# Compressed-branch probabilities in the sparse-attention task: transposition, high/low split and staging buffers moved one trip earlier in the head loop

A Trainium2 kernel in Tile, reviewed for correctness before it was run.

## The reference

~~~python
import math
import jax, jax.numpy as jnp
from jax import lax
import numpy as np
D_MODEL = 4096
BATCH = 1
SEQ = 256
DEPTH = 1
MIX_WIDTH = D_MODEL
ML_HEADS = 8
ML_DV = MIX_WIDTH // 2 // ML_HEADS
ML_DQK = ML_DV // 2
ML_WIDTH = ML_HEADS * ML_DV
ML_QK_WIDTH = ML_HEADS * ML_DQK
ML_CHUNK = 64
ML_CONV = 4
NSA_HEADS = 16
NSA_HD = (MIX_WIDTH - ML_WIDTH) // NSA_HEADS
NSA_GROUPS = 4
NSA_HPG = NSA_HEADS // NSA_GROUPS
NSA_WIDTH = NSA_HEADS * NSA_HD
NSA_KV_WIDTH = NSA_GROUPS * NSA_HD
CMP_STRIDE = 16
CMP_LEN = 2 * CMP_STRIDE
CMP_HIDDEN = 2 * NSA_HD
SEL_LEN = 64
SEL_TOPK = 16
SEL_QBLOCK = 64
WIN = 512
WIN_QBLOCK = 128
N_BRANCH = 3
REL_BUCKETS = 32
REL_MAX_DIST = 128
PLE_DIM = 256
EPS = 1e-6
NEG_INF = -1e30
FORCE_SCORE = 1e4
IN_SPLITS = (ML_QK_WIDTH, ML_QK_WIDTH, ML_WIDTH, ML_WIDTH, ML_WIDTH, ML_HEADS, ML_HEADS,
             NSA_WIDTH, NSA_KV_WIDTH, NSA_KV_WIDTH, NSA_KV_WIDTH, NSA_KV_WIDTH,
             NSA_KV_WIDTH, NSA_KV_WIDTH, NSA_HEADS * N_BRANCH, NSA_WIDTH)
IN_WIDTH = sum(IN_SPLITS)
kernel_name = 'hymba_mlstm_nsa_block'
def _split(u, widths):
    offs = np.cumsum(widths)[:-1].tolist()
    return jnp.split(u, offs, axis=-1)
def _rmsnorm(x, w):
    xf = x.astype(jnp.float32)
    y = xf * lax.rsqrt(jnp.mean(xf * xf, axis=-1, keepdims=True) + EPS)
    return (y * w.astype(jnp.float32)).astype(x.dtype)
def _causal_conv(x, w):
    K, S = w.shape[0], x.shape[1]
    xp = jnp.pad(x, ((0, 0), (K - 1, 0), (0, 0)))
    return sum(xp[:, j:j + S] * w[j] for j in range(K))
def _rel_bucket(dist):
    n = jnp.maximum(dist, 0)
    max_exact = REL_BUCKETS // 2
    nf = jnp.maximum(n, 1).astype(jnp.float32)
    large = max_exact + (jnp.log(nf / max_exact) / math.log(REL_MAX_DIST / max_exact)
                         * (REL_BUCKETS - max_exact)).astype(jnp.int32)
    large = jnp.minimum(large, REL_BUCKETS - 1)
    return jnp.where(n < max_exact, n, large)
def _masked_softmax(scores, mask):
    s = jnp.where(mask, scores, NEG_INF)
    return jnp.where(mask, jax.nn.softmax(s, axis=-1), 0.0)
def _mlstm(q, k, v, log_i, log_f):
    B, S, NH, _ = q.shape
    nc = S // ML_CHUNK
    def to_chunks(a):
        a = a.astype(jnp.float32).reshape((B, nc, ML_CHUNK) + a.shape[2:])
        return jnp.swapaxes(jnp.moveaxis(a, 1, 0), 2, 3)
    tril = jnp.tril(jnp.ones((ML_CHUNK, ML_CHUNK), dtype=bool))
    def step(carry, xs):
        C, n, m = carry
        qc, kc, vc, li, lf = xs
        b = jnp.cumsum(lf, axis=-1)
        D = jnp.where(tril, b[..., :, None] - b[..., None, :] + li[..., None, :], -jnp.inf)
        a = b + m[..., None]
        m_t = jnp.maximum(a, jnp.max(D, axis=-1))
        Dw = jnp.exp(D - m_t[..., None])
        inter = jnp.exp(a - m_t)
        sc = jnp.einsum('bhtd,bhsd->bhts', qc, kc) * Dw
        num = inter[..., None] * jnp.einsum('bhtd,bhdv->bhtv', qc, C) + jnp.einsum('bhts,bhsv->bhtv', sc, vc)
        den = inter * jnp.einsum('bhtd,bhd->bht', qc, n) + jnp.sum(sc, axis=-1)
        h = num / jnp.maximum(jnp.abs(den), jnp.exp(-m_t))[..., None]
        bL = b[..., -1]
        w = bL[..., None] - b + li
        m_new = jnp.maximum(bL + m, jnp.max(w, axis=-1))
        wk = jnp.exp(w - m_new[..., None])
        decay = jnp.exp(bL + m - m_new)
        C_new = decay[..., None, None] * C + jnp.einsum('bhs,bhsd,bhsv->bhdv', wk, kc, vc)
        n_new = decay[..., None] * n + jnp.einsum('bhs,bhsd->bhd', wk, kc)
        return (C_new, n_new, m_new), h
    init = (jnp.zeros((B, NH, ML_DQK, ML_DV), jnp.float32),
            jnp.zeros((B, NH, ML_DQK), jnp.float32),
            jnp.zeros((B, NH), jnp.float32))
    _, h = lax.scan(step, init, (to_chunks(q), to_chunks(k), to_chunks(v),
                                 to_chunks(log_i), to_chunks(log_f)))
    h = jnp.moveaxis(jnp.swapaxes(h, 2, 3), 0, 1)
    return h.reshape(B, S, NH, ML_DV)
def _compress(x, pe, w1, w2):
    B, S, G, hd = x.shape
    seg = x.reshape(B, S // CMP_STRIDE, CMP_STRIDE, G, hd)
    blk = jnp.concatenate([seg[:, :-1], seg[:, 1:]], axis=2) + pe[:, None, :]
    blk = jnp.moveaxis(blk, 2, 3).reshape(B, -1, G, CMP_LEN * hd)
    return jax.nn.silu(blk @ w1) @ w2
def _nsa(q, kc, vc, ks, vs, kwin, vwin, g, q_norm_w, k_norm_w,
         pe_k, pe_v, k_w1, k_w2, v_w1, v_w2, rel_bias):
    B, S = q.shape[:2]
    G, Hg, hd = NSA_GROUPS, NSA_HPG, NSA_HD
    scale = hd ** -0.5
    t = jnp.arange(S)
    qg = _rmsnorm(q.reshape(B, S, G, Hg, hd), q_norm_w)
    kcmp = _rmsnorm(_compress(kc.reshape(B, S, G, hd), pe_k, k_w1, k_w2), k_norm_w[0])
    vcmp = _compress(vc.reshape(B, S, G, hd), pe_v, v_w1, v_w2)
    n_cmp = S // CMP_STRIDE - 1
    cmp_start = jnp.arange(n_cmp) * CMP_STRIDE
    dist_c = t[:, None] - (cmp_start + CMP_LEN - 1)[None, :]
    bias_c = rel_bias[_rel_bucket(dist_c)].reshape(S, n_cmp, G, Hg).transpose(2, 3, 0, 1)
    sc = jnp.einsum('bsghd,bcgd->bghsc', qg, kcmp).astype(jnp.float32) * scale + bias_c.astype(jnp.float32)
    p_c = _masked_softmax(sc, dist_c >= 0)
    o_c = jnp.einsum('bghsc,bcgd->bsghd', p_c.astype(vcmp.dtype), vcmp)
    n_sel = S // SEL_LEN
    sel_start = jnp.arange(n_sel) * SEL_LEN
    overlap = ((cmp_start[:, None] < sel_start[None, :] + SEL_LEN)
               & (cmp_start[:, None] + CMP_LEN > sel_start[None, :])).astype(jnp.float32)
    imp = jnp.einsum('bghsc,cn->bgsn', p_c, overlap)
    cur = (t // SEL_LEN)[:, None]
    blk_i = jnp.arange(n_sel)[None, :]
    forced = (blk_i == 0) | (blk_i == cur) | (blk_i == cur - 1)
    imp = jnp.where(forced, FORCE_SCORE, imp)
    imp = jnp.where(blk_i > cur, NEG_INF, imp)
    k_top = min(SEL_TOPK, n_sel)
    _, idx = lax.top_k(imp, k_top)
    ks_b = _rmsnorm(ks.reshape(B, n_sel, SEL_LEN, G, hd), k_norm_w[1]).transpose(0, 3, 1, 2, 4)
    vs_b = vs.reshape(B, n_sel, SEL_LEN, G, hd).transpose(0, 3, 1, 2, 4)
    nqb = S // SEL_QBLOCK
    q_blocks = jnp.moveaxis(qg.reshape(B, nqb, SEL_QBLOCK, G, Hg, hd), 1, 0)
    idx_blocks = idx.reshape(B, G, nqb, SEL_QBLOCK, k_top).transpose(2, 0, 1, 3, 4)
    t_blocks = t.reshape(nqb, SEL_QBLOCK)
    tbl = rel_bias.reshape(REL_BUCKETS, G, Hg).transpose(1, 0, 2)
    bi = jnp.arange(B)[:, None, None, None]
    gi = jnp.arange(G)[None, :, None, None]
    n_keys = k_top * SEL_LEN
    def sel_block(args):
        qb, ib, tb = args
        kg = ks_b[bi, gi, ib].reshape(B, G, SEL_QBLOCK, n_keys, hd)
        vg = vs_b[bi, gi, ib].reshape(B, G, SEL_QBLOCK, n_keys, hd)
        pos = (ib[..., None] * SEL_LEN + jnp.arange(SEL_LEN)).reshape(B, G, SEL_QBLOCK, n_keys)
        dist = tb[:, None] - pos
        bias = jnp.moveaxis(tbl[gi, _rel_bucket(dist)], -1, 2)
        s = jnp.einsum('bqghd,bgqkd->bghqk', qb, kg).astype(jnp.float32) * scale + bias.astype(jnp.float32)
        pr = _masked_softmax(s, (dist >= 0)[:, :, None])
        return jnp.einsum('bghqk,bgqkd->bqghd', pr.astype(vg.dtype), vg)
    o_s = lax.map(sel_block, (q_blocks, idx_blocks, t_blocks))
    o_s = jnp.moveaxis(o_s, 0, 1).reshape(B, S, G, Hg, hd)
    nwb = S // WIN_QBLOCK
    n_back = WIN // WIN_QBLOCK
    def band(a):
        ap = jnp.pad(a, ((0, 0), (WIN, 0), (0, 0), (0, 0))).reshape(B, nwb + n_back, WIN_QBLOCK, G, hd)
        return jnp.concatenate([ap[:, j:j + nwb] for j in range(n_back + 1)], axis=2)
    kwb = band(_rmsnorm(kwin.reshape(B, S, G, hd), k_norm_w[2]))
    vwb = band(vwin.reshape(B, S, G, hd))
    qw = qg.reshape(B, nwb, WIN_QBLOCK, G, Hg, hd)
    kw_len = (n_back + 1) * WIN_QBLOCK
    qi = jnp.arange(WIN_QBLOCK)
    ki = jnp.arange(kw_len)
    dist_w = qi[:, None] + WIN - ki[None, :]
    k_abs = jnp.arange(nwb)[:, None, None] * WIN_QBLOCK - WIN + ki[None, None, :]
    mask_w = (dist_w >= 0) & (dist_w < WIN) & (k_abs >= 0)
    bias_w = rel_bias[_rel_bucket(dist_w)].reshape(WIN_QBLOCK, kw_len, G, Hg).transpose(2, 3, 0, 1)
    s = jnp.einsum('bnqghd,bnkgd->bnghqk', qw, kwb).astype(jnp.float32) * scale + bias_w.astype(jnp.float32)
    pr = _masked_softmax(s, mask_w[None, :, None, None])
    o_w = jnp.einsum('bnghqk,bnkgd->bnqghd', pr.astype(vwb.dtype), vwb).reshape(B, S, G, Hg, hd)
    gs = jax.nn.sigmoid(g.reshape(B, S, G, Hg, N_BRANCH))
    o = gs[..., 0:1] * o_c + gs[..., 1:2] * o_s + gs[..., 2:3] * o_w
    return o.reshape(B, S, NSA_WIDTH)
def setup_inputs(seed: int = 0) -> dict:
    key = jax.random.key(seed)
    ks = jax.random.split(key, 20)
    L = DEPTH
    def nrm(k, shape, s):
        return s * jax.random.normal(k, shape, jnp.float32)
    return {
        'x': nrm(ks[0], (BATCH, SEQ, D_MODEL), 1.0),
        'p': nrm(ks[1], (DEPTH, BATCH, SEQ, PLE_DIM), 1.0),
        'norm_w': 1.0 + nrm(ks[2], (L, D_MODEL), 0.05),
        'w_in': nrm(ks[3], (L, D_MODEL, IN_WIDTH), D_MODEL ** -0.5),
        'ml_conv_w': nrm(ks[4], (L, ML_CONV, 2 * ML_QK_WIDTH), ML_CONV ** -0.5),
        'ml_i_bias': nrm(ks[5], (L, ML_HEADS), 0.1),
        'ml_f_bias': 3.0 + nrm(ks[6], (L, ML_HEADS), 0.5),
        'ml_head_norm_w': 1.0 + nrm(ks[7], (L, ML_HEADS, ML_DV), 0.05),
        'nsa_q_norm_w': 1.0 + nrm(ks[8], (L, NSA_HD), 0.05),
        'nsa_k_norm_w': 1.0 + nrm(ks[9], (L, N_BRANCH, NSA_HD), 0.05),
        'cmp_pe_k': nrm(ks[10], (L, CMP_LEN, NSA_HD), 0.1),
        'cmp_pe_v': nrm(ks[11], (L, CMP_LEN, NSA_HD), 0.1),
        'cmp_k_w1': nrm(ks[12], (L, CMP_LEN * NSA_HD, CMP_HIDDEN), (CMP_LEN * NSA_HD) ** -0.5),
        'cmp_k_w2': nrm(ks[13], (L, CMP_HIDDEN, NSA_HD), CMP_HIDDEN ** -0.5),
        'cmp_v_w1': nrm(ks[14], (L, CMP_LEN * NSA_HD, CMP_HIDDEN), (CMP_LEN * NSA_HD) ** -0.5),
        'cmp_v_w2': nrm(ks[15], (L, CMP_HIDDEN, NSA_HD), CMP_HIDDEN ** -0.5),
        'rel_bias': nrm(ks[16], (REL_BUCKETS, NSA_HEADS), 0.5),
        'w_out': nrm(ks[17], (L, MIX_WIDTH, D_MODEL), MIX_WIDTH ** -0.5),
        'ple_proj': nrm(ks[18], (L, PLE_DIM, D_MODEL), PLE_DIM ** -0.5),
        'ple_gate': nrm(ks[19], (L, D_MODEL, D_MODEL), D_MODEL ** -0.5),
    }
def reference(x, p, norm_w, w_in, ml_conv_w, ml_i_bias, ml_f_bias, ml_head_norm_w,
              nsa_q_norm_w, nsa_k_norm_w, cmp_pe_k, cmp_pe_v, cmp_k_w1, cmp_k_w2,
              cmp_v_w1, cmp_v_w2, rel_bias, w_out, ple_proj, ple_gate):
    B, S, _ = x.shape
    for layer in range(DEPTH):
        h = _rmsnorm(x, norm_w[layer])
        u = h @ w_in[layer]
        (ml_q, ml_k, ml_v, ml_o, ml_z, ml_i, ml_f,
         ns_q, ns_kc, ns_vc, ns_ks, ns_vs, ns_kw, ns_vw, ns_g, ns_z) = _split(u, IN_SPLITS)
        qk = jax.nn.silu(_causal_conv(jnp.concatenate([ml_q, ml_k], axis=-1), ml_conv_w[layer]))
        mq, mk = jnp.split(qk, 2, axis=-1)
        mq = mq.reshape(B, S, ML_HEADS, ML_DQK)
        mk = mk.reshape(B, S, ML_HEADS, ML_DQK) * (ML_DQK ** -0.5)
        mv = ml_v.reshape(B, S, ML_HEADS, ML_DV)
        log_i = (ml_i + ml_i_bias[layer]).astype(jnp.float32)
        log_f = jax.nn.log_sigmoid((ml_f + ml_f_bias[layer]).astype(jnp.float32))
        hm = _rmsnorm(_mlstm(mq, mk, mv, log_i, log_f).astype(x.dtype), ml_head_norm_w[layer])
        y_ml = hm.reshape(B, S, ML_WIDTH) * jax.nn.sigmoid(ml_o) * jax.nn.silu(ml_z)
        y_ns = _nsa(ns_q, ns_kc, ns_vc, ns_ks, ns_vs, ns_kw, ns_vw, ns_g,
                    nsa_q_norm_w[layer], nsa_k_norm_w[layer], cmp_pe_k[layer], cmp_pe_v[layer],
                    cmp_k_w1[layer], cmp_k_w2[layer], cmp_v_w1[layer], cmp_v_w2[layer],
                    rel_bias) * jax.nn.silu(ns_z)
        x = x + jnp.concatenate([y_ml, y_ns], axis=-1) @ w_out[layer]
        x = x + jax.nn.sigmoid(x @ ple_gate[layer]) * (p[layer] @ ple_proj[layer])
    return x
_drawn_inputs = setup_inputs
def setup_inputs(seed=0):
    import zlib
    import numpy as np
    out = dict(_drawn_inputs(seed))
    spreads = {}
    factors = {'ml_i_bias': 64.0,
     'ml_head_norm_w': 5.669,
     'nsa_q_norm_w': 8.0,
     'nsa_k_norm_w': 8.0,
     'cmp_pe_k': 8.0,
     'cmp_pe_v': 5.381,
     'rel_bias': 6.063}
    for name, (base, spread) in spreads.items():
        noise = np.random.default_rng([zlib.crc32(name.encode()), seed]).standard_normal(out[name].shape)
        drawn = base * np.exp(spread * noise) if base else spread * noise
        out[name] = __import__('jax').numpy.asarray(drawn.astype(out[name].dtype))
    for name, factor in factors.items():
        out[name] = (out[name] * factor).astype(out[name].dtype)
    return out
~~~

## The kernel before

This version passed the check below.

Parts that the change does not touch are left out, as marked.

~~~python
from collections import deque
from contextlib import ExitStack
import numpy as np
import concourse.bass as bass
import concourse.tile as tile
from concourse import mybir
from concourse._compat import with_exitstack
from concourse.masks import make_identity
F32 = mybir.dt.float32
F32R = mybir.dt.float32r
AF = mybir.ActivationFunctionType
OP = mybir.AluOpType
AX = mybir.AxisListType
S = 256
D = 4096
EPS = 1e-6
NEG = -1e30
NCMP = 15
HD = 128
COLS = {"kc": 10256, "vc": 10768, "ks": 11280, "vs": 11792, "kw": 12304, "vw": 12816}
COLS.update({f"nq{i}": 8208 + 512 * i for i in range(4)})
COLS.update({f"mq{i}": 512 * i for i in range(2)})
COLS.update({f"mk{i}": 1024 + 512 * i for i in range(2)})
COLS.update({f"mv{i}": 2048 + 512 * i for i in range(4)})
GATES = [("nz", 0), ("nz", 1), ("mz", 0), ("mo", 0), ("mz", 1), ("mo", 1)]
GATE0 = {"nz": 13376, "mz": 6144, "mo": 4096}
EARLY = {-9: ("vs", "vw"), -8: ("mv0", "mv1"), -7: ("ks", "kw")}
ORDER = ["kc", "vc", "small", -9, -8, -7,
         "nq0", "nq1", "nq2", "nq3", "mq0", "mk0", "mq1", "mk1", "mv2", "mv3"]
WIDE = [n for n in ORDER if n != "small" and n not in EARLY]
LOOK = 3
XN = (16, 19, 22, 25)
RAWB = 6
HALVES = slice(0, 256), slice(256, 512)
# ... lines 35 to 38 left out
MIXED = (3, 5, 7, 9, 11, 13)
LATE = (7, 9, 11)
MORE = 1
# ... lines 42 to 47 left out
PROJ = [("p", 0), ("p", 1)]
FULL = _plan((0,), (3, 5, 7, (9, 11), 13, 1), (2, 4, 6, 8, 10, 12), (14, 15))
SIX = _plan((0, 1), MIXED, (2, 4, 6, 8, 10, 12), (14, 15))
TWICE = (3, (5, 7), 9, 11, (13, 1))
SHIFT = _plan((0,), TWICE, (2, 4, 6, 8, 10), (12, 14, 15))
PLANS = {g: FULL for g in (-5, -4, -3, -2, 1, 2)}
PLANS[-9] = PLANS[-7] = SIX
PLANS[-8] = _plan((0, 1, 2, 3, 4, 5), (7, 9, 11, 13), (6, 8, 10, 12), (14, 15))
CMP_AT = range(2, 12, 3)
# ... lines 57 to 66 left out
def hymba_block(ctx: ExitStack, tc: tile.TileContext, a, out: bass.AP):
    nc = tc.nc
    MM = nc.tensor.matmul
    cp = ctx.enter_context(tc.tile_pool(name="consts", bufs=1))
    sm_ = ctx.enter_context(tc.tile_pool(name="smalls", bufs=1))
    wk = ctx.enter_context(tc.tile_pool(name="work", bufs=1))
    psp = ctx.enter_context(tc.tile_pool(name="psum", bufs=1, space=bass.MemoryType.PSUM))
    drp = ctx.enter_context(tc.tile_pool(name="dram", bufs=1, space=bass.MemoryType.DRAM))
    ctx.enter_context(tc.manual_schedule())
    def bank(bset, i, shape):
        if bset:
            return side(i, shape)
        return psp.tile(shape, F32, tag=f"mm{i // 2}", name=f"mm{i // 2}", bufs=2)
    def side(i, shape):
        return psp.tile(shape, F32, tag=f"sd{i}", name=f"sd{i}")
    def utile(shape):
        return wk.tile(shape, F32, tag="u", name="u", bufs=3)
    def sqtile(shape):
        return wk.tile(shape, F32, tag="sq", name="sq")
    def stile(shape):
        return wk.tile(shape, F32, tag="s", name="s", bufs=3)
    def pttile(shape):
        return wk.tile(shape, F32, tag="pt", name="pt", bufs=2)
    def small(shape, tag, bufs=2):
        return sm_.tile(shape, F32, tag=tag, name=tag, bufs=bufs)
    tables = deque()
    def const(name, shape):
        t = cp.tile(shape, F32, name=name + "_c")
        tables.append(lambda: nc.sync.dma_start(t, a[name]))
        return t
    pad = sm_.tile([128, 16], F32, name="pad")
    nw = cp.tile([128, 32], F32, name="nw")
# ... lines 99 to 102 left out
    oh = wk.tile([33, 912], F32R, tag="sq", name="oh")
# ... lines 104 to 106 left out
    nc.scalar.activation(pad[:, 0:1], warm[:, 1:2], AF.Copy)
    wps = side(3, [128, 512])
    for n in (512, 512, 128):
        MM(wps[:, 0:n], warm[:, 128:256], warm[:, 0:n], start=True, stop=True)
    idn = cp.tile([128, 128], F32, name="idn")
    make_identity(nc, idn)
    epst = cp.tile([128, 1], F32, name="epst")
# ... lines 114 to 123 left out
    w2 = wk.tile([128, 4, 128], F32, tag="w2", name="w2")
    tables.append(lambda: nc.sync.dma_start(w2, a["w2"]))
    rt = cp.tile([128, 2], F32, name="rt")
    cw = cp.tile([128, 3], F32, name="cw")
    biasc = cp.tile([128, 23, 16], F32, name="biasc")
    nc.gpsimd.memset(biasc[:, 15:23], NEG)
    gi = cp.tile([128, 2, 64], F32, name="gi")
    sg = cp.tile([128, 2, 48], F32, name="sg")
    kct = cp.tile([128, 4, 32], F32, name="kct")
    nc.gpsimd.memset(kct, 0.0)
    hmask = cp.tile([128, 4], F32, name="hmask")
# ... lines 135 to 137 left out
    mrow = cp.tile([8, 256], F32, name="mrow")
    gt = cp.tile([128, 3, 8], F32, name="gt")
    em = cp.tile([128, 2, 8], F32, name="em")
    hss = cp.tile([128, 2, 8], F32, name="hss")
    rr = cp.tile([128, 2, 8], F32, name="rr")
    mrow_d = drp.tile([8, 256], F32, name="mrow_d")
    rext_d = drp.tile([16, 384], F32, name="rext_d")
# ... lines 145 to 188 left out
    relr = oh[:, 864:896]
    p0 = side(0, [16, 384])
    p1 = side(1, [128, 15, 32])
    def split_rel():
        nc.vector.tensor_copy(relr[:, 0:16], rel33)
        nc.vector.tensor_sub(relr[:, 16:32], rel33, relr[:, 0:16])
    def bias_products():
        for i in range(2):
            MM(p0, relr[:, 16 * i:16 * i + 16], oh[:, 0:384], start=(i == 0), stop=(i == 1))
        for c in range(15):
            i0 = 384 + 128 - 16 * c - 31 + 255
            MM(p1[:, c, :], oh[:, i0:i0 + 128], relr, start=True, stop=True)
    def t_tables():
        rext = stile([16, 384])
# ... lines 203 to 213 left out
    def transposed(u, t):
        p = side(t, [128, 4, 128])
        for i in range(4):
            nc.tensor.transpose(p[:, i, :], u[:, t, i * 128:(i + 1) * 128], idn)
        return p
    held = {}
    def t_c(ps, flag, kv):
# ... lines 221 to 223 left out
        ct = wk.tile([128, 4, 256], F32, tag="qt", name="ct", bufs=2)
        held[f"c{kv}"] = ct
        pp = [transposed(u, 0), transposed(u, 1)]
        yield
        nc.scalar.activation(ct[:, :, 0:128], pp[0], AF.Copy)
        nc.vector.tensor_copy(ct[:, :, 128:256], pp[1])
        done.add(f"tc{kv}")
        yield
    xq = [None] * 4
    def t_xp():
        for q in range(4):
            if q % 2 == 0:
                held["xq"] = wk.tile([128, 2, 8, 120], F32, tag=f"nat{q // 2}", name="xq")
# ... lines 237 to 258 left out
    def t_small(st):
        while "own-9" not in done:
            yield
        p = side(0, [128, 2, 64])
        for t in range(2):
            MM(p[:, t, :], st[:, t * 128:(t + 1) * 128], fold, start=True, stop=True)
        yield
        for t in range(2):
# ... lines 267 to 269 left out
        yield
        p = side(0, [8, 2, 256])
        for t in range(2):
            for k in range(2):
# ... lines 274 to 303 left out
        yield
        p = side(1, [128, 5, 8])
        for i, src in enumerate((li[:, 0:128], gx, li[:, 128:256], ft[:, 0:128], ft[:, 128:256])):
            nc.tensor.transpose(p[:, i, :], src, idn[0:8, 0:8])
# ... lines 308 to 325 left out
    def t_k(u, br):
        if br == 0:
            for i, n in enumerate(("kh", "kl")):
                held[n] = wk.tile([128, 4, 2, 256], F32R, tag=f"nat{i}", name=n)
        kh, kl = held["kh"], held["kl"]
        yield from normed(u)
        pp = [transposed(u, 0), transposed(u, 1)]
        yield
        c = cw[:, br + 1:br + 2]
        for t in range(2):
            r = slice(t * 128, (t + 1) * 128)
            nc.scalar.activation(kh[:, :, br, r], pp[t], AF.Copy, scale=c)
            nc.vector.scalar_tensor_tensor(kl[:, :, br, r], pp[t], c, kh[:, :, br, r], op0=OP.mult, op1=OP.subtract)
        yield
    def t_cmp1(ps):
# ... lines 341 to 346 left out
    def t_cmp2():
        hs = held["hs"]
        hp = wk.tile([128, 2, 4, 128], F32, tag="qt", name="hp", bufs=2)
        nc.gpsimd.memset(hp, 0.0)
        yield
        pp = [side(2, [128, 2, 60]), side(3, [128, 2, 60])]
        for kv in range(2):
            r = slice(64 * kv, 64 * kv + 60)
            for c in range(2):
                nc.tensor.transpose(pp[kv][:, c, :], hs[r, c * 128:(c + 1) * 128], idn[r, r])
        yield
        hk = stile([128, 2, 60])
        nc.vector.tensor_copy(hk, pp[0])
        for h in range(4):
            for c in range(2):
                nc.vector.tensor_copy(hp[:, c, :, 32 * h:32 * h + NCMP],
                                      pp[1][:, c, :].rearrange("p (g b) -> p g b", b=NCMP))
            if h % 2:
                yield
        pk = side(2, [60, 128])
        pv = side(3, [128, 4, 128])
        for c in range(2):
            MM(pk, hk[:, c, :], w2[:, c, :], start=(c == 0), stop=(c == 1))
        for g in range(4):
            for c in range(2):
                MM(pv[:, g, :], hp[:, c, g, :], w2[:, 2 + c, :], start=(c == 0), stop=(c == 1))
        yield
        ss = small([128, 1], "ss1")
        kn = stile([60, 128])
        nc.scalar.activation(kn, pk, AF.Square, accum_out=ss[0:60])
        vh, vl = held["vcmp"] = [wk.tile([128, 4, 128], F32R, tag=tag, name=n)
                                 for n, tag in (("vh", "vcmp"), ("vl", "w2"))]
        nc.scalar.activation(vh, pv, AF.Copy)
        nc.vector.tensor_sub(vl, pv, vh)
        yield
        rsqrt(ss[0:60], ss[0:60], HD)
        kn = stile([60, 128])
        nc.scalar.activation(kn, pk, AF.Copy, scale=ss[0:60, 0:1])
        yield
        p = side(3, [128, 60])
        nc.tensor.transpose(p, kn, idn[0:60, 0:60])
        yield
        nc.vector.tensor_scalar(kct[:, :, 0:NCMP], p.rearrange("p (g b) -> p g b", b=NCMP), cw[:, 0:1], None, op0=OP.mult)
        done.add("cmp")
        yield
    unread = deque()
    def t_evac(ps, flag):
        held[flag] = evac_u(ps, flag)
        unread.append(flag)
        yield
    def t_norm(flag, g):
        while g and f"bd{g - 1}" not in done:
            yield
        yield from normed(held[flag])
        done.add(f"n{flag}")
    def t_nq(flag, g):
        while f"n{flag}" not in done:
            yield
        u = held.pop(flag)
        pp = [transposed(u, 0), transposed(u, 1)]
        unread.remove(flag)
        yield
        qh, ql = (wk.tile([128, 4, 256], F32R, tag="qt", name=n, bufs=2) for n in ("qh", "ql"))
        qt = sqtile([128, 4, 256])
        for t in range(2):
            r = slice(t * 128, (t + 1) * 128)
            nc.scalar.activation(qh[:, :, r], pp[t], AF.Copy)
            nc.vector.tensor_sub(ql[:, :, r], pp[t], qh[:, :, r])
        yield
        nc.scalar.activation(qt[:, :, 0:128], pp[0], AF.Copy)
        nc.vector.tensor_copy(qt[:, :, 128:256], pp[1])
        tb = {}
        def load_tb(h):
            tb[h] = wk.tile([128, 256], F32, tag="tb", name="tb", bufs=4)
            nc.gpsimd.dma_start(tb[h], bass.AP(tensor=rext_d.tensor,
                                               offset=rext_d.offset + (4 * g + h) * 384 + 1,
                                               ap=[[1, 128], [1, 256]]))
        for h in range(2):
            load_tb(h)
        yield
        while "cmp" not in done:
            yield
        pt_ = side(1, [128, 256])
        for h in range(4):
            MM(pt_[32 * h:32 * h + 32], kct[:, g, :], qt[:, h, :], start=True, stop=True)
        yield
        ct = stile([128, 256])
        nc.scalar.activation(ct, pt_, AF.Copy)
        yield
        pc = side(2, [128, 2, 4, 32])
        for t in range(2):
            nc.tensor.transpose(pc[:, t].rearrange("p h c -> p (h c)"), ct[:, t * 128:(t + 1) * 128], idn)
        bd = wk.tile([128, 2, 4, 128], F32R, tag="sq", name="bd")
        sc = small([128, 8, 32], "sc", 1)
        nc.gpsimd.memset(sc, 0.0)
        scv = sc[:, :, 0:NCMP]
        yield
        for t in range(2):
            nc.vector.tensor_tensor(scv[:, 4 * t:4 * t + 4], pc[:, t, :, 0:NCMP],
                                    biasc[:, 8 - 8 * t:23 - 8 * t, 4 * g:4 * g + 4].rearrange("p c h -> p h c"), op=OP.add)
        m8 = small([128, 8], "mx8")
        nc.vector.tensor_reduce(m8, scv, axis=AX.X, op=OP.max)
        nc.vector.tensor_tensor(scv, scv, m8[:, :, None].to_broadcast([128, 8, NCMP]), op=OP.subtract)
        sg4 = sg.rearrange("p t (h b) -> p t h b", b=3)
        def cmp_exp():
            nc.scalar.activation(scv, scv, AF.Exp)
        def cmp_scale():
            sm = small([128, 8], "sm8")
            nc.vector.tensor_reduce(sm, scv, axis=AX.X, op=OP.add)
            nc.vector.reciprocal(sm, sm)
            nc.vector.tensor_tensor(sm.rearrange("p (t h) -> p t h", t=2), sm.rearrange("p (t h) -> p t h", t=2),
                                    sg4[:, :, 4 * g:4 * g + 4, 0], op=OP.mult)
            nc.vector.tensor_tensor(scv, scv, sm[:, :, None].to_broadcast([128, 8, NCMP]), op=OP.mult)
            for t in range(2):
                nc.vector.tensor_tensor(scv[:, 4 * t:4 * t + 4], scv[:, 4 * t:4 * t + 4],
                                        mask01[:, t, None, :].to_broadcast([128, 4, NCMP]), op=OP.mult)
            vh, vl = held["vcmp"]
            for h in range(4):
                nc.scalar.activation(bd[:, 0, h, :], vh[:, g, :], AF.Copy, scale=hmask[:, h:h + 1])
            nc.vector.tensor_tensor(bd[:, 1], vl[:, g, None, :].to_broadcast([128, 4, 128]),
                                    hmask[:, :, None].to_broadcast([128, 4, 128]), op=OP.mult)
        def cmp_trans(pp):
            for t in range(2):
                nc.tensor.transpose(pp[:, t, :], sc[:, 4 * t:4 * t + 4, :].rearrange("p h c -> p (h c)"), idn)
        def cmp_values(pct):
            for t in range(2):
                for i, j in ((0, 0), (1, 0), (0, 1)):
                    MM(o[t].rearrange("p h d -> p (h d)"), pct[:, i, t, :], bd[:, j].rearrange("p h d -> p (h d)"),
                       start=(i, j) == (0, 0), stop=False)
        o = [side(2, [128, 4, 128]), side(3, [128, 4, 128])]
        kh, kl, v = held["kh"], held["kl"], held["v"]
        units = [(h, t) for h in range(4) for t in range(2)]
        sb, mx, sums, ptb, psd = {}, {}, {}, {}, {}
        def scores(i):
            h, t = units[i]
            n = 128 * (t + 1)
            psd[i] = side(0, [128, n, 2])
            r = slice(t * 128, (t + 1) * 128)
            k2, kl2 = (m[:, g, :, 0:n].rearrange("p b s -> p s b") for m in (kh, kl))
            MM(psd[i], qh[:, h, r], k2, start=True, stop=False)
            MM(psd[i], ql[:, h, r], k2, start=False, stop=False)
            MM(psd[i], qh[:, h, r], kl2, start=False, stop=True)
            if t == 0 and h + 2 < 4:
                load_tb(h + 2)
        def bias_max(i):
            h, t = units[i]
            n = 128 * (t + 1)
            sb[i] = stile([128, 2, n])
            bias = tb[h][:, n - 1::-1] if n == 256 else tb[h][:, 127::-1]
            nc.vector.tensor_tensor(sb[i], psd[i].rearrange("p s b -> p b s"), bias[:, None, :].to_broadcast([128, 2, n]), op=OP.add)
            mx[i] = small([128, 2], "mx2", 3)
            nc.vector.tensor_reduce(mx[i], sb[i], axis=AX.X, op=OP.max, negate=True)
        def expo(i):
            sums[i] = small([128, 2], "sm2", 3)
            for b in range(2):
                nc.scalar.activation(sb[i][:, b], sb[i][:, b], AF.Exp, bias=mx[i][:, b:b + 1],
                                     accum_out=sums[i][:, b:b + 1])
        def coef(i):
            h, t = units[i]
            nc.vector.reciprocal(sums[i], sums[i])
            nc.vector.tensor_mul(sums[i], sums[i], sg4[:, t, 4 * g + h, 1:3])
        def scale(i):
            for b in range(2):
                nc.scalar.activation(sb[i][:, b], sb[i][:, b], AF.Copy, scale=sums[i][:, b:b + 1])
        def trans(i):
            h, t = units[i]
            if i:
                psd[i] = side(1, [128, 2, t + 1, 128])
            else:
                tp = side(1, [128, 4, 128])
                psd[0] = tp[:, 0:2].rearrange("p b (s q) -> p b s q", s=1)
                tp = tp[:, 2:4]
                cmp_trans(tp)
                psd["c"] = tp
            for b in range(2):
                for s in range(t + 1):
                    nc.tensor.transpose(psd[i][:, b, s, :], sb[i][:, b, s * 128:(s + 1) * 128], idn)
        def copy_pt(i):
            h, t = units[i]
            ptb[i] = pttile([128, 2, t + 1, 128])
            nc.vector.tensor_copy(ptb[i], psd[i])
        def pv(i):
            h, t = units[i]
            for b in range(2):
                for s in range(t + 1):
                    MM(o[t][:, h, :], ptb[i][:, b, s, :], v[:, s, b, g * 128:(g + 1) * 128],
                       start=False, stop=(i == 6 + t and b == 1 and s == t))
        def at(f, i):
            if 0 <= i < 8:
                f(i)
        for i in range(12):
            at(scores, i)
            if i == 4:
                cmp_values(pct)
            at(trans, i - 3)
            at(pv, i - 4)
            at(bias_max, i)
            if i == 0:
                cmp_exp()
            elif i == 1:
                cmp_scale()
            elif i == 3:
                pct = wk.tile([128, 2, 2, 128], F32R, tag="pt", name="pct", bufs=2)
                nc.scalar.activation(pct[:, 0], psd["c"], AF.Copy)
                nc.vector.tensor_sub(pct[:, 1], psd["c"], pct[:, 0])
            elif i == 4:
                done.add(f"bd{g}")
            at(copy_pt, i - 3)
            at(expo, i)
            if i < 8:
                behind.append(lambda i=i: (coef(i), scale(i)))
            yield
        if g % 2 == 0:
            nat[2 + g // 2] = wk.tile([128, 2, 1024], F32, tag=f"nat{2 + g // 2}", name=f"y{2 + g // 2}")
        y = nat[2 + g // 2]
        for t in range(2):
            nc.scalar.activation(y[:, t, (g % 2) * 512:(g % 2) * 512 + 512], o[t].rearrange("p h d -> p (h d)"), AF.Copy)
        done.add(f"nq{g}")
        yield
    def t_mqk(flag, k, j):
        u = held.pop(flag)
        pp = [transposed(u, 0), transposed(u, 1)]
        unread.remove(flag)
        c = utile([128, 4, 264])
        nc.gpsimd.memset(c[:, :, 0:3], 0.0)
        yield
        nc.scalar.activation(c[:, :, 3:131], pp[0], AF.Copy)
        nc.vector.tensor_copy(c[:, :, 131:259], pp[1])
        yield
        acc = sqtile([128, 4, 256])
        for h in range(4):
            w = cwt[:, 8 * k + 4 * j + h]
            nc.vector.tensor_scalar(acc[:, h], c[:, h, 0:256], w[:, 0:1], None, op0=OP.mult)
            for i in range(1, 4):
                nc.vector.scalar_tensor_tensor(acc[:, h], c[:, h, i:i + 256], w[:, i:i + 1], acc[:, h],
                                               op0=OP.mult, op1=OP.add)
            yield
        r = wk.tile([128, 4, 256], F32, tag="qt", name="mqk", bufs=2)
        nc.scalar.activation(r, acc, AF.Silu)
        held[f"m{k}"] = r
        yield
    def new_mv(i):
        mv = wk.tile([128, 2080], F32, tag="ab"[i], name="mv")
        held[f"mv{i}"] = mv[:, 0:2056].rearrange("p (t h d) -> p t h d", t=2, h=4)
        nc.gpsimd.memset(held[f"mv{i}"][:, :, :, 256:257], 1.0)
    def t_mv(ps, flag, j):
        if j == 2:
            new_mv(1)
        for t in range(2):
            scaled(held["mv1"][:, t, 2 * (j % 2):2 * (j % 2) + 2, 0:256],
                   ps[t].rearrange("p (h d) -> p h d", d=256), t, t == 0)
        done.add(flag)
        yield
    def t_mlstm(j):
        while j and "ev_mv2" not in done:
            yield
        q, k, v = held["m0"], held["m1"], held[f"mv{j}"]
        mbs = {}
        def load_m(hl):
            mbs[hl] = wk.tile([128, 2, 128], F32, tag="tb", name="mb", bufs=4)
            nc.gpsimd.dma_start(mbs[hl], bass.AP(tensor=mrow_d.tensor, offset=mrow_d.offset + (4 * j + hl) * 256,
                                                 ap=[[0, 128], [1, 256]]))
        for hl in range(2):
            load_m(hl)
        y = nat[j] = wk.tile([128, 2, 1024], F32, tag=f"nat{j}", name=f"y{j}")
        yield
        st = [{} for _ in range(4)]
        def scores(hl):
            ps = st[hl]["ps"] = side(hl % 2, [128, 3, 128])
            MM(ps[:, 0:2, :].rearrange("p a b -> p (a b)"), k[:, hl, 0:128], q[:, hl, :], start=True, stop=True)
            MM(ps[:, 2, :], k[:, hl, 128:256], q[:, hl, 128:256], start=True, stop=True)
        def decay(hl):
            h, mb = 4 * j + hl, mbs.pop(hl)
            if hl + 2 < 4:
                load_m(hl + 2)
            w = st[hl]["w"] = stile([128, 3, 128])
            tm = st[hl]["tm"] = stile([128, 2, 128])
            nc.vector.tensor_tensor(tm, mb, future[:, None, :].to_broadcast([128, 2, 128]), op=OP.add)
            nc.scalar.activation(w[:, 1], mb[:, 1], AF.Exp, bias=gt[:, 1, h:h + 1], scale=-1.0)
        def decay2(hl):
            h, w, tm = 4 * j + hl, st[hl]["w"], st[hl]["tm"]
            nc.scalar.activation(w[:, 0], tm[:, 0], AF.Exp, bias=gt[:, 0, h:h + 1], scale=-1.0)
            nc.scalar.activation(w[:, 2], tm[:, 1], AF.Exp, bias=gt[:, 2, h:h + 1], scale=-1.0)
        def weigh(hl):
            sc = st[hl]["sc"] = pttile([128, 3, 128])
            nc.vector.scalar_tensor_tensor(sc, st[hl]["ps"], 128 ** -0.5, st[hl]["w"], op0=OP.mult, op1=OP.mult)
        def values(hl):
            sc = st[hl]["sc"]
            n = st[hl]["n"] = [side(2, [128, 257]), side(3, [128, 257])]
            MM(n[0], sc[:, 0], v[:, 0, hl, :], start=True, stop=True)
            MM(n[1], sc[:, 1], v[:, 0, hl, :], start=True, stop=False)
            MM(n[1], sc[:, 2], v[:, 1, hl, :], start=False, stop=True)
        def normal(hl):
            h, n = 4 * j + hl, st[hl]["n"]
            dn = small([128, 2], "dn")
            for t in range(2):
                den = n[t][:, 256:257]
                d = dn[:, t:t + 1]
                nc.vector.tensor_tensor(d, den, em[:, t, h:h + 1], op=OP.max)
                nc.vector.scalar_tensor_tensor(d, den, -1.0, d, op0=OP.mult, op1=OP.max)
# ... lines 647 to 665 left out
    def new_stat(c):
        sh[c] = wk.tile([128, 4, 256], F32R, tag=f"sh{c}", name=f"sh{c}")
        sl[c] = wk.tile([128, 4, 256], F32R, tag=f"sl{c}", name=f"sl{c}")
    cb = {}
    def mixed_tiles(kp, tag="b"):
        if tag == "e":
            if kp in (3, 7, 11):
                held["cb"] = wk.tile([128, 2, 2, 4, 128], F32R, tag={3: "a", 7: "nat2", 11: "nat3"}[kp], name="cb")
            t = held["cb"][:, int(kp in (5, 9, 13))]
            return t[:, 0], t[:, 1]
        if tag == "t":
            return [[wk.tile([128, 2, 128], F32R, tag="tb", name="cb", bufs=4) for _ in range(2)] for _ in range(2)]
        if kp == MORE:
            t = wk.tile([128, 2, 4, 128], F32R, tag="a" if tag == "b" else "b", name="cb")
        elif kp in (3, 5):
            t = wk.tile([128, 2, 4, 128], F32R, tag="qt", name="cb", bufs=2)
        elif kp == 7:
            t = wk.tile([128, 2, 4, 128], F32R, tag="sq", name="cb")
        elif kp == 13:
            return [wk.tile([128, 4, 128], F32R, tag="pt", name="cb", bufs=2) for _ in range(2)]
        else:
            if kp == 9:
                held["cb"] = wk.tile([128, 2, 2, 4, 128], F32R, tag=tag, name="cb")
# ... lines 689 to 717 left out
    def t_stat(chunks, weighted, bset=1, pace=2, pause=0):
        def chunk(c, col0, gate, flag):
            src, o = nat[col0 // 1024], col0 % 1024
            scales = col0 // 128 in weighted
            pp = [bank(bset, 2 * (c % 2) + half, [128, 2, 256]) for half in range(2)]
            for i in range(4):
                for t in range(2):
                    k = o + i * 128
                    nc.tensor.transpose(pp[i // 2][:, i % 2, t * 128:(t + 1) * 128], src[:, t, k:k + 128], idn)
            yield
            new_stat(c)
            f = {}
            for half in range(2):
                p, hs = pp[half], slice(2 * half, 2 * half + 2)
                w = [hnw[:, col0 // 128 + 2 * half + i:col0 // 128 + 2 * half + i + 1] for i in range(2)] if scales else None
                if 2 * c + half in MIXED or flag in (f"y{MORE // 2}", f"r{MORE // 2}") and half == MORE % 2:
# ... lines 734 to 748 left out
            for half in range(2):
                p, hs = pp[half], slice(2 * half, 2 * half + 2)
                if scales and half in f:
                    nc.vector.tensor_sub(sl[c][:, hs].rearrange("p k t -> p (k t)"),
                                         f[half].rearrange("p a t -> p (a t)"),
                                         sh[c][:, hs].rearrange("p k t -> p (k t)"))
                elif scales:
                    for i in range(2):
                        k = col0 // 128 + 2 * half + i
# ... lines 758 to 799 left out
    def wide_group(name, w, stat_flag, post, marks=None):
# ... lines 801 to 804 left out
        def start():
            if prev:
                require(prev)
            box["ps"] = [psp.tile([128, 512], F32, tag=f"mm{t}", name=f"mm{t}", bufs=2) for t in range(2)]
        for u in range(16):
            def mm(hi, lo, u=u):
                for j in range(2):
                    c, k = divmod(2 * u + j, 4)
                    first, last = (u == 0 and j == 0), (u == 15 and j == 1)
                    for s, m, st in ((sh, hi, first), (sl, hi, False)):
                        for t in range(2):
                            MM(box["ps"][t], s[c][:, k, t * 128:(t + 1) * 128], stream(m, j), start=st, stop=False)
                    for t in range(2):
                        MM(box["ps"][t], sh[c][:, k, t * 128:(t + 1) * 128], stream(lo, j), start=False, stop=last)
            def pre(u=u):
                if u == 0:
# ... lines 821 to 844 left out
    def p1_post(name):
        kind, i = name[:2], name[2:]
        i = int(i) if i.isdigit() else 0
        def post(ps, flag):
            if name == "kc":
                add(t_c(ps, flag, 0))
                urgent.append(t_mix((3, 5), "e", "e"))
            elif name == "vc":
                add(t_c(ps, flag, 1), t_xp())
            elif kind == "nq":
                evac(ps, flag)
                third.append(t_norm(flag, i))
                add(t_nq(flag, i))
            elif kind in ("mq", "mk"):
                evac(ps, flag)
                add(t_mqk(flag, int(kind == "mk"), i))
                if name == "mk0":
                    add(t_mlstm(0))
                if name == "mk1":
                    third.append(t_late())
                    add(t_mix(LATE[:1], "x"), t_mlstm(1))
            elif kind == "mv":
                if i == 2:
                    require("nq3")
# ... lines 869 to 872 left out
    def small_group():
# ... lines 874 to 881 left out
        def pre():
            require(prev)
            box["ps"] = [psp.tile([128, 512], F32, tag=f"mm{t}", name=f"mm{t}", bufs=2) for t in range(2)]
        for u in range(4):
            def mm(hi, lo, u=u):
                for j in range(8):
                    c, k = divmod(8 * u + j, 4)
                    MM(box["ps"][0][:, 0:256], hi[:, j], sh[c][:, k], start=(u == 0 and j == 0), stop=False)
                    MM(box["ps"][0][:, 0:256], hi[:, j], sl[c][:, k], start=False, stop=(u == 3 and j == 7))
            gemm_unit(a["w_small"][u], mm, pre if u == 0 else None,
                      post if u == 3 else None, kind="narrow")
    cbox = {}
    def cmp_unit(u):
        def pre():
            if u == 0:
                require("own-9")
                cbox["ps"] = side(3, [128, 256])
            if u % 4 == 0:
                require(f"xq{u // 4}")
        def mm(raw, _):
            o = cbox["ps"]
            for j in range(2):
                l = 2 * u + j
                for kv in range(2):
                    MM(o[64 * kv:64 * kv + 60], xq[l // 8][:, l % 8, 60 * kv:60 * kv + 60],
                       raw[:, j, 256 * kv:256 * kv + 256], start=(l == 0), stop=(l == 31))
        gemm_unit(a["w1"][u], mm, pre, (lambda: urgent.append(t_cmp1(cbox["ps"]))) if u == 15 else None, kind="raw")
    def t_p():
# ... lines 910 to 912 left out
        ph, pl = (wk.tile([128, 2, 256], F32R, tag=tag, name=n) for n, tag in (("ph", "w2"), ("pl", "vcmp")))
# ... lines 914 to 918 left out
    def load_x(g, t):
        if t == 0:
            nat[g] = wk.tile([128, 2, 1024], F32, tag=f"nat{g}", name=f"x1_{g}")
# ... lines 922 to 1022 left out
    def t_early_own(g, own, us):
# ... lines 1024 to 1030 left out
        if g == -9:
            held["v"] = wk.tile([128, 2, 2, 512], F32, tag="b", name="vsw")
        elif g == -8:
            new_mv(0)
        for j in range(2):
            for t in range(2):
                if g == -9:
                    scaled(held["v"][:, t, 1 - j], us[j][:, t], t, t == 0)
                elif g == -8:
                    scaled(held["mv0"][:, t, 2 - 2 * j:4 - 2 * j, 0:256],
                           us[j][:, t].rearrange("p (h d) -> p h d", d=256), t, t == 0)
# ... lines 1042 to 1047 left out
    def emit(seq):
        for acc, s, m in seq:
            MM(acc.t, s, m, start=acc.i == 0, stop=acc.i == acc.n - 1)
            acc.i += 1
    def pair_group(g, w, stat):
# ... lines 1053 to 1058 left out
        def start():
            if g == -9:
                require("tc1")
            elif g == -6:
                require("ev_mv2")
                require("ev_mv3")
# ... lines 1065 to 1110 left out
        def sums(kp, k):
            r0, r = raw[kp]
            if k == 0:
                nc.vector.tensor_add(cols(r0, 1), cols(r0, 1), cols(r0, 0))
            elif k == 1:
                nc.vector.tensor_add(cols(r0, 0), cols(r0, 0), cols(r, 0))
            else:
# ... lines 1118 to 1128 left out
        def c_unit(kp, k, last):
            split = split_and_sum
            def mm(hi, lo):
                bl = blocks(kp)
                if last:
# ... lines 1134 to 1142 left out
                    for c in HALVES:
                        for i in range(4):
                            bl, k_, hi, lo = tail[i]
                            for s, m in ((0, hi), (1, hi), (0, lo)):
                                MM(own[t][j].t[:, c], bl(k_, t)[s], stream(m, j, c), start=False, stop=i == 3 and m is lo and c is HALVES[1])
                    return
                for j in range(2):
# ... lines 1150 to 1189 left out
        def p_unit(j):
# ... lines 1191 to 1197 left out
            def mm(hi, lo):
                ps, ph, pl = box["ps"], held["ph"], held["pl"]
                for t in range(2):
                    tk = slice(t * 128, (t + 1) * 128)
                    for k in range(2):
                        MM(ps[t], ph[:, k, tk], stream(hi, k), start=(k == 0), stop=False)
                        MM(ps[t], pl[:, k, tk], stream(hi, k), start=False, stop=False)
                        MM(ps[t], ph[:, k, tk], stream(lo, k), start=False, stop=(k == 1))
            def t_pj():
                if j == 0:
                    pj[0] = wk.tile([128, 2, 2, 512], F32, tag="a", name="pj")
# ... lines 1209 to 1216 left out
        for i, (kind, kp) in enumerate(plan):
            if kind == "C":
                for k in range(2):
                    c_unit(kp, k, g == 7 and i >= len(plan) - 2)
                    if g == -8 and 2 * i + k in CMP_AT:
                        for u in range(4):
                            cmp_unit(4 * CMP_AT.index(2 * i + k) + u)
            elif kind == "a":
                a_units(kp)
            elif kind == "c":
                c_units(kp, i == marks)
            else:
# ... lines 1229 to 1239 left out
        def end():
            if fin:
                fin()
            if g < -6:
                urgent.append(t_early_own(g, own, us))
            elif g < 0:
                urgent.append(t_gate_own(g, own, us))
            elif g < 4:
                urgent.append(t_x1_own(g, own))
            else:
# ... lines 1250 to 1258 left out
    for name in ORDER:
        if name == "small":
            small_group()
        elif name in EARLY:
            pair_group(name, a["w_early"][name + 9], "e")
            if name == -7:
# ... lines 1265 to 1274 left out
    def load(n):
# ... lines 1276 to 1280 left out
        raws[n] = wk.tile([128, 8, 64] if units[n]["kind"] == "narrow" else [128, 2, 512], F32, tag="raw", name="raw", bufs=RAWB)
# ... lines 1282 to 1286 left out
        if n in XN:
            j = XN.index(n)
            nat[j] = wk.tile([128, 2, 1024], F32, tag=f"nat{j}", name=f"xn{j}")
            nc.sync.dma_start(nat[j], a["x"][:, j * 1024:(j + 1) * 1024].rearrange("(t p) c -> p t c", p=128))
        elif n >= 16 and tables:
            tables.popleft()()
    held_raw = [0]
    def split_tiles():
        return (wk.tile([128, 2, 512], F32R, tag="whi", name="whi", bufs=LOOK + 1),
                wk.tile([128, 2, 512], F32R, tag="wlo", name="wlo", bufs=LOOK + 1))
# ... lines 1297 to 1312 left out
    def split_high(n):
# ... lines 1314 to 1319 left out
        elif kind == "narrow":
            hl = wk.tile([128, 8, 128], F32R, tag="whi", name="whl", bufs=LOOK + 1)
# ... lines 1322 to 1326 left out
            lows[n] = low
        elif kind == "pair":
            lows[n] = units[n]["split"](r)
        else:
# ... lines 1331 to 1350 left out
    N = len(units)
# ... lines 1352 to 1446 left out
def kernel(**inputs):
# ... lines 1448 to 1451 left out
    args = {n: nc.dram_tensor(f"in_{n}", v.shape, mybir.dt.from_np(v.dtype), kind="ExternalInput").ap()
            for n, v in arrays.items()}
    out = nc.dram_tensor("out_x", (S, D), F32, kind="ExternalOutput").ap()
# ... lines 1455 to 1459 left out
~~~

## The change

The compressed-attention probabilities are now transposed, split into high and low parts and staged at trip 2 of the pipelined loop in `t_nq`, instead of sharing trip 3 with the first window/selection transpose. They get their own PSUM tile in bank `sd1` and two small tiles under the `tb` tag, so in this loop the `pt` ring serves only the per-unit probabilities. Building the masked value operand `bd` becomes its own step, `cmp_spread`, so that trip 1 carries less scalar and vector work.

~~~diff
--- before.py
+++ after.py
@@ -459,20 +459,22 @@
             nc.vector.tensor_tensor(scv, scv, sm[:, :, None].to_broadcast([128, 8, NCMP]), op=OP.mult)
             for t in range(2):
                 nc.vector.tensor_tensor(scv[:, 4 * t:4 * t + 4], scv[:, 4 * t:4 * t + 4],
                                         mask01[:, t, None, :].to_broadcast([128, 4, NCMP]), op=OP.mult)
+        def cmp_spread():
             vh, vl = held["vcmp"]
             for h in range(4):
                 nc.scalar.activation(bd[:, 0, h, :], vh[:, g, :], AF.Copy, scale=hmask[:, h:h + 1])
             nc.vector.tensor_tensor(bd[:, 1], vl[:, g, None, :].to_broadcast([128, 4, 128]),
                                     hmask[:, :, None].to_broadcast([128, 4, 128]), op=OP.mult)
-        def cmp_trans(pp):
+        def cmp_trans():
+            pp = psd["c"] = side(1, [128, 2, 128])
             for t in range(2):
                 nc.tensor.transpose(pp[:, t, :], sc[:, 4 * t:4 * t + 4, :].rearrange("p h c -> p (h c)"), idn)
         def cmp_values(pct):
             for t in range(2):
                 for i, j in ((0, 0), (1, 0), (0, 1)):
-                    MM(o[t].rearrange("p h d -> p (h d)"), pct[:, i, t, :], bd[:, j].rearrange("p h d -> p (h d)"),
+                    MM(o[t].rearrange("p h d -> p (h d)"), pct[i][:, t, :], bd[:, j].rearrange("p h d -> p (h d)"),
                        start=(i, j) == (0, 0), stop=False)
         o = [side(2, [128, 4, 128]), side(3, [128, 4, 128])]
         kh, kl, v = held["kh"], held["kl"], held["v"]
         units = [(h, t) for h in range(4) for t in range(2)]
@@ -509,16 +511,9 @@
             for b in range(2):
                 nc.scalar.activation(sb[i][:, b], sb[i][:, b], AF.Copy, scale=sums[i][:, b:b + 1])
         def trans(i):
             h, t = units[i]
-            if i:
-                psd[i] = side(1, [128, 2, t + 1, 128])
-            else:
-                tp = side(1, [128, 4, 128])
-                psd[0] = tp[:, 0:2].rearrange("p b (s q) -> p b s q", s=1)
-                tp = tp[:, 2:4]
-                cmp_trans(tp)
-                psd["c"] = tp
+            psd[i] = side(1, [128, 2, t + 1, 128])
             for b in range(2):
                 for s in range(t + 1):
                     nc.tensor.transpose(psd[i][:, b, s, :], sb[i][:, b, s * 128:(s + 1) * 128], idn)
         def copy_pt(i):
@@ -535,21 +530,24 @@
             if 0 <= i < 8:
                 f(i)
         for i in range(12):
             at(scores, i)
-            if i == 4:
+            if i == 2:
+                cmp_trans()
+            elif i == 4:
                 cmp_values(pct)
             at(trans, i - 3)
             at(pv, i - 4)
             at(bias_max, i)
             if i == 0:
                 cmp_exp()
             elif i == 1:
                 cmp_scale()
-            elif i == 3:
-                pct = wk.tile([128, 2, 2, 128], F32R, tag="pt", name="pct", bufs=2)
-                nc.scalar.activation(pct[:, 0], psd["c"], AF.Copy)
-                nc.vector.tensor_sub(pct[:, 1], psd["c"], pct[:, 0])
+            elif i == 2:
+                pct = [wk.tile([128, 2, 128], F32R, tag="tb", name="pct", bufs=4) for _ in range(2)]
+                nc.scalar.activation(pct[0], psd["c"], AF.Copy)
+                nc.vector.tensor_sub(pct[1], psd["c"], pct[0])
+                cmp_spread()
             elif i == 4:
                 done.add(f"bd{g}")
             at(copy_pt, i - 3)
             at(expo, i)
~~~

## The check

The check is the build for the chip, then a run in the instruction-level simulator with its race detector on. The run must end, and the outputs must be finite and agree with the reference within bounds. The ways it can end:

A. it passes
B. a data race: two accesses to the same memory (SBUF, PSUM or DRAM) that nothing orders, a PSUM bank conflict among them
C. a semaphore race: a wait that different increments can meet, or an increment or clear that is not ordered with a wait and can change what the wait sees
D. deadlock or hang: instructions wait on each other for ever, whether the build finds the cycle, the simulator stops, or the run times out
E. NaN or inf turns up in an output or on the way
F. wrong values: finite, but they differ from the reference by more than the check allows
G. a read of memory that was never written or still holds another tile's data, or an access out of bounds
H. the build refuses the kernel: no space, an operand or instruction that the hardware rules do not allow, or a check of the builder such as low-precision accumulation
I. the chip stops the program with an error

## The review, before the run

The values should not change, so the risk lies in slots and order.

**Tag `tb` (4 slots).** This deserves the least trust. `load_tb` fills one tile per head:
- Heads 0 and 1 are loaded before the loop.
- Head 2 is loaded in `scores(0)`.
- Head 3 is loaded in `scores(2)`, through `if t == 0 and h + 2 < 4`.

`units` runs (0,0), (0,1), (1,0), (1,1), and so on. `bias_max` therefore reads `tb[0]` at trips 0 and 1, `tb[1]` at 2 and 3, `tb[2]` at 4 and 5, and `tb[3]` at 6 and 7.

The new line `pct = [wk.tile([128, 2, 128], F32R, tag="tb", name="pct", bufs=4) for _ in range(2)]` runs at trip 2, after `scores(2)` has claimed the slot of head 3. The tiles still needed then are `tb[1]` (read by `bias_max(3)`), `tb[2]` and `tb[3]`. Only the slot of `tb[0]` can be free. Two `pct` tiles bring the demand to five against four.

`pct[0]` takes the free slot. `nc.vector.tensor_sub(pct[1], psd["c"], pct[0])` then needs the slot of `tb[1]`, which is not released before `bias_max(3)`, a vector instruction written one trip later. With the order fixed by `tc.manual_schedule()`, the vector queue would wait on its own later instruction.

**Can reordering rescue it?** Suppose `bias_max(3)` may overtake the `tensor_sub`.
1. `bias_max(3)` writes `sb[3] = stile(...)`. Tag `s` has three slots, held by `sb[0]`, `sb[1]` and `sb[2]`.
2. `sb[0]` is released only after `trans(0)` reads it.
3. `trans(0)` writes `psd[0] = side(1, ...)`. Bank `sd1` has one slot, held by `psd["c"]`.
4. `psd["c"]` is released only after both of its readers, and one of them is the blocked `tensor_sub` into `pct[1]`.

The cycle is `pct[1]` → `tb[1]` → `bias_max(3)` → `sb[3]` → `trans(0)` → `sd1` → `pct[1]`. No engine order removes it. It arises at the first group, g = 0, from this task's own tiles, so the omitted lines cannot supply a slot.

In the old code `pct` was one `pt` tile at trip 3. Together with `ptb[0]` it filled the two `pt` slots, and `cmp_values` released it before `copy_pt(1)`.

**Bank `sd1`.** The order is `pt_`, then `psd["c"]`, then `psd[0]`. `pt_` is drained by the `ct` copy before the loop. The new tile is 1 KiB and fits a bank. By itself this is safe.

**Tag `pt`.** `copy_pt(2)` at trip 5 follows `pv(0)` at trip 4, so two slots suffice.

**`bd` in tag `sq`.** `qt` is read by the `pt_` matmuls before the first write of `bd`, now at trip 2. The next `t_norm` waits for `bd{g}`, set at trip 4 after `cmp_values`. Safe.

**`sc`.** It is exponentiated at trip 0, scaled and masked at trip 1, and transposed at trip 2. The dependencies follow the data. Safe.

**Shapes and dtypes.** Each `pct` tile is 1 KiB per partition, equal to a `[128, 256]` float32 tile. `pct[i][:, t, :]` matches the list. Safe.

**Operand rules.** The subtraction takes one operand from PSUM and one from SBUF, within the limit of one PSUM tensor input per vector instruction that the Trainium skill's "PSUM — Partial Sum Buffer" gives.

**Accumulation.** `cmp_values` still opens both `o[t]` banks with `start` before `pv(0)` at trip 4, and the last `pv` closes each one. The numerics are unchanged.

**Races and uninitialised reads.** There are no hand-written semaphores in the changed code. `sc` is zeroed, and both halves of `bd` and `pct` are fully written before use. A stale read would require a slot to be handed over before its last reader, and release waits for all accessors.

The slot cycle should be found when the kernel is built.

Chances: A 4%, B 1%, C 1%, D 88%, E 0.5%, F 1%, G 2%, H 2%, I 0.5%.

Forecast: D

## The result

The version deadlocked.

~~~text
DeadlockException: Deadlock detected!
Tile raw_3909 (needed by I-3910, InstDMACopy from kernel.py::1284) is waiting for a slot of tag 'raw' (without tag= or offset=, a tile's tag is its name) of pool 'work' (bufs=6); all of that tag's slots are held by raw_3712, raw_3735, raw_3755, raw_3779, raw_3822, raw_3862.
Tile pct_3893 (needed by I-3895, InstTensorTensor from kernel.py::548) is waiting for a slot of tag 'tb' of pool 'work' (bufs=4); all of that tag's slots are held by pct_3892, tb_3709, tb_3807, tb_3883.
Tile sd1_3930 (needed by I-3931, InstMatmult from kernel.py::518) is waiting for a slot of tag 'sd1' (without tag= or offset=, a tile's tag is its name) of pool 'psum' (bufs=1); all of that tag's slots are held by sd1_3885.
If the tiles on a line above must be live at the same time, raise bufs= for their tag or give some of them another tag.
  line 1453, in kernel: with tile.TileContext(nc) as tc:
~~~

## The repair

A later version passed the same check. Against the failing version:

~~~diff
--- before.py
+++ after.py
@@ -537,19 +537,20 @@
                 cmp_values(pct)
             at(trans, i - 3)
             at(pv, i - 4)
             at(bias_max, i)
             if i == 0:
                 cmp_exp()
             elif i == 1:
                 cmp_scale()
             elif i == 2:
-                pct = [wk.tile([128, 2, 128], F32R, tag="tb", name="pct", bufs=4) for _ in range(2)]
+                pct = [sm_.tile([128, 2, 128], F32R, tag="pct", name="pct", bufs=1),
+                       wk.tile([128, 2, 128], F32R, tag="tb", name="pcl", bufs=4)]
                 nc.scalar.activation(pct[0], psd["c"], AF.Copy)
                 nc.vector.tensor_sub(pct[1], psd["c"], pct[0])
                 cmp_spread()
             elif i == 4:
                 done.add(f"bd{g}")
             at(copy_pt, i - 3)
             at(expo, i)
             if i < 8:
                 behind.append(lambda i=i: (coef(i), scale(i)))
~~~

## Why

The fault is the second tile of `pct = [wk.tile([128, 2, 128], F32R, tag="tb", name="pct", bufs=4) for _ in range(2)]`. Tag `tb` has four slots and already carries one bias table per head.

**Count within one group**
- `load_tb` runs for heads 0 and 1 before the loop. It runs for head 2 in `scores(0)` and for head 3 in `scores(2)`.
- `units` runs head by head with two entries each. `bias_max` therefore reads `tb[0]` at trips 0 and 1, `tb[1]` at trips 2 and 3, `tb[2]` at 4 and 5, and `tb[3]` at 6 and 7.
- In trip 2, when the `pct` lines run, only `tb[0]` has had its last read. `tb[1]`, `tb[2]` and `tb[3]` are live, and two `pct` tiles make five tiles for four slots.

The message shows this count. `pct_3893`, needed by the tensor_tensor at line 548, waits for `tb`. Its slots are held by `pct_3892` and three tiles named `tb`. Counted through the diff, line 548 is `nc.vector.tensor_sub(pct[1], psd["c"], pct[0])`.

**Code order**
1. Trip 2: `cmp_trans()` writes `psd["c"]` in `sd1`.
2. Trip 2: `bias_max(2)` reads `tb[1]`.
3. Trip 2: the activation writes `pct[0]`, then `tensor_sub` must write `pct[1]`. This is the waiter.
4. Trip 3: `trans(0)` claims `sd1`.
5. Trip 3: `bias_max(3)` reads `tb[1]` for the last time.
6. Trip 4: `cmp_values(pct)` reads `pct[0]` for the last time.

Every instruction that could free a `tb` slot stands after the waiter. The first of them, `bias_max(3)`, is on the same vector engine. `pct[0]` cannot go either, because `cmp_values` also needs `pct[1]`.

Letting `bias_max(3)` overtake would not help. `sb[3]` needs the slot of `sb[0]`, since tag `s` has three. That slot is freed by `trans(0)`, which needs `sd1`, and `sd1` is freed by the blocked `tensor_sub`.

**The other two lines of the message.** Line 518 is the transpose in `trans`. It waits for `sd1_3885`, which is consistent with `psd["c"]` still lacking its last read by the `tensor_sub`. The `raw` line is a weight load whose ring is full. The repair changes neither bank `sd1` nor the `raw` ring, and the repaired version passes, so both waits are consequences.

**The repair**
- `pct[0]` moves to `sm_.tile([128, 2, 128], F32R, tag="pct", name="pct", bufs=1)`. This line removes the deadlock.
- `pct[1]` stays in `tb` under the name `pcl`. Demand at trip 2 is now `tb[1]`, `tb[2]`, `tb[3]` and `pcl`, exactly four. `pcl` takes the slot of `tb[0]`, whose last reader `bias_max(1)` lies a trip earlier.
- One slot for `pct` is enough, because `cmp_values` reads it at trip 4, before the next group's trip 2.

This cures the fault, because the surplus demand is gone. The name `pcl` has no part in the cure, nor do the earlier `cmp_trans`, the split-off `cmp_spread` or the list indexing `pct[i][:, t, :]`, all of which the passing version keeps. Raising `bufs` to 5 at every `tb` site would follow the tool's advice; not run.

**Not settled.** The message does not name the group. It also does not say whether the vector engine was held by plain program order or by the longer chain through `sb[3]`. It lists no wait on tag `s`, which fits plain order. How the six `raw` tiles were to drain lies in omitted lines.

## On a chip

The build stops with `DeadlockException`, so no program reaches a chip. If the same slot waits were carried out there, the kernel would hang: the Trainium skill's "PSUM — Partial Sum Buffer" states that the VectorE queue is strict FIFO, so the blocked subtraction would keep `bias_max(3)` behind it. That consequence rests on this page and the code; not run.

## The review in hindsight

The review was right in letter and cause. The deciding step was to list which `tb` tiles still had a reader after trip 2 and add the two new ones: "Two `pct` tiles bring the demand to five against four." It then placed the freeing read, `bias_max(3)`, one trip after the blocked `tensor_sub` on the same engine. The message's four holders, one `pct` and three `tb` tiles, together with the waiting `pct_3893` are that count.

It went on to ask whether reordering could rescue the code and followed the chain through tags `s` and `sd1`. The `sd1` link appears in the message as the blocked transpose in `trans`. No wait on tag `s` is listed, so that part of the chain is sound by the code but not shown by the run.

The statement that it arises at "g = 0" follows from the code being the same for every group; the message does not confirm the group. The blocked `raw` load was not foreseen, but it is a consequence and depends on omitted lines.

## What to carry to other kernels

When a scratch tile is moved into a tag that other tiles already use, count the tiles of that tag still to be read at the new tile's first write, trip by trip, and compare the sum with `bufs`. If a slot's last reader stands later in the code than that write, check whether that reader waits on the write through its engine's order, its data or a slot of another tag; here the freeing read was one trip later on the same engine. Moving work to an earlier trip can change this count even when the data flow stays correct. In a deadlock message with several waits, look first for the one whose holders can be released only by instructions behind the waiter; the others may be consequences.
